# A change to a kernel

A Trainium2 kernel in Tile. Each change is traced through the code before it is run; then its result is given, and at the end why.

## The inputs

From the reference program:

~~~python
D_MODEL = 2048
BATCH = 1
SEQ = 256
DEPTH = 1
MEM_LEN = 256
RMS_EPS = 1e-6
A_HEADS = 12
A_HEAD_DIM = 128
A_WIDTH = A_HEADS * A_HEAD_DIM
MOBA_BLOCK = 256
MOBA_TOPK = 3
MOBA_Q_CHUNK = 32
REL_BUCKETS = 32
REL_MAX_DIST = 128
B_HEAD_DIM = 64
B_WIDTH = 1536
B_HEADS = B_WIDTH // B_HEAD_DIM
DECAY_LORA = max(32, int(round(1.8 * math.sqrt(D_MODEL) / 32)) * 32)
AAA_LORA = DECAY_LORA
LNX_EPS = 64e-5
C_HEADS = 4
C_HEAD_DIM = 256
C_WIDTH = C_HEADS * C_HEAD_DIM
N_BRANCHES = 3
IN_SPLITS = (3 * A_WIDTH, A_WIDTH, 3 * B_WIDTH, B_WIDTH, DECAY_LORA, AAA_LORA, C_WIDTH, C_WIDTH, N_BRANCHES * D_MODEL)
IN_WIDTH = sum(IN_SPLITS)
kernel_name = 'hybrid_moba_rwkv7_mem_block'
_first_inputs = setup_inputs
_narrow_inputs = setup_inputs
~~~

The reference program's inputs, by name, type and shape:

~~~text
x: float32 [1, 256, 2048]
mem: float32 [1, 256, 2048]
rel_bias: float32 [32, 12]
norm_g: float32 [1, 2048]
mem_norm_g: float32 [1, 2048]
w_in: float32 [1, 2048, 20672]
rw_mu_r: float32 [1, 1536]
rw_mu_k: float32 [1, 1536]
rw_mu_v: float32 [1, 1536]
rw_mu_w: float32 [1, 96]
rw_mu_a: float32 [1, 96]
rw_w0: float32 [1, 1536]
rw_w_decay2: float32 [1, 96, 1536]
rw_a0: float32 [1, 1536]
rw_w_aaa2: float32 [1, 96, 1536]
rw_k_k: float32 [1, 1536]
rw_k_a: float32 [1, 1536]
rw_r_k: float32 [1, 24, 64]
rw_lnx_w: float32 [1, 1536]
rw_lnx_b: float32 [1, 1536]
w_mem_kv: float32 [1, 2048, 2048]
w_proj_a: float32 [1, 1536, 2048]
w_proj_b: float32 [1, 1536, 2048]
w_proj_c: float32 [1, 1024, 2048]
w_out: float32 [1, 2048, 2048]
final_norm_g: float32 [2048]
~~~

## The kernel

This version passes the check below. Parts that the changes do not touch are left out, as marked.

~~~python
import math
from collections import deque
from contextlib import ExitStack
import numpy as np
import concourse.bass as bass
import concourse.tile as tile
from concourse import mybir
from concourse._compat import with_exitstack
FT = mybir.dt.float32
FR = mybir.dt.float32r
AF = mybir.ActivationFunctionType
OP = mybir.AluOpType
AX = mybir.AxisListType
T = 256
D = 2048
HA = 12
BW = 1536
NG = 6
KC = 4
CW = 256
NEG = -1.0e30
DECAY = -math.exp(-0.5)
def bucket_onehot():
    dist = 255 - np.arange(256)
    nf = np.maximum(dist, 16).astype(np.float32)
    large = 16 + (np.log(nf / np.float32(16)) / np.float32(math.log(8.0)) * np.float32(16)).astype(np.int32)
    b = np.where(dist < 16, dist, np.minimum(large, 31))
    return (np.arange(32)[:, None] == b[None, :]).astype(np.float32)
@with_exitstack
def tile_hybrid(ctx: ExitStack, tc: tile.TileContext, x, mem, rel_bias, norm_g, mem_norm_g, w_in,
# ... lines 31 to 34 left out
    const = ctx.enter_context(tc.tile_pool(name="const", bufs=1))
    big = ctx.enter_context(tc.tile_pool(name="big", bufs=1))
    wp = ctx.enter_context(tc.tile_pool(name="wp", bufs=1))
    stat = ctx.enter_context(tc.tile_pool(name="stat", bufs=2))
    psum = ctx.enter_context(tc.tile_pool(name="psum", bufs=1, space=bass.MemoryType.PSUM))
    dram = ctx.enter_context(tc.tile_pool(name="dram", bufs=1, space=bass.MemoryType.DRAM))
    ctx.enter_context(tc.manual_schedule())
    def ps_main():
        return psum.tile([128, 512], FT, name="pm", bufs=2)
    def ps_side():
        return psum.tile([128, 512], FT, name="psd", bufs=6)
    hT = big.tile([128, 16, 2, 256], FR, name="hT")
    ya = big.tile([128, 12, 256], FT, name="ya")
    yb = big.tile([128, 12, 256], FT, name="yb")
    p0 = ExitStack()
    xp = p0.enter_context(tc.tile_pool(name="xp", bufs=1))
    x_sb = xp.tile([128, 2, D], FT, name="x_sb")
    xv = x[0].rearrange("(t p) d -> p t d", p=128)
    for h in range(2):
        for t in range(2):
            cs = slice(h * D // 2, (h + 1) * D // 2)
            (nc.scalar if t else nc.sync).dma_start(x_sb[:, t, cs], xv[:, t, cs])
    ident = const.tile([128, 128], FT, name="ident")
    pool.memset(ident, 1.0)
    pool.affine_select(ident, ident, pattern=[[1, 128]], compare_op=OP.is_equal, fill=0.0,
                       base=0, channel_multiplier=-1)
    def flat(ap):
        n = 1
        for s in ap.shape:
            n *= s
        return bass.AP(tensor=ap.tensor, offset=ap.offset, ap=[[128, n // 128], [1, 128]])
    PC = {}
    def load_params(which, tag, eng):
        prow = xp.tile([128, 128], FT, name="prow" + tag)
        pool.memset(prow, 0.0)
        r0 = 0
        for nm, ap, n in which:
            if n:
                eng.dma_start(prow[r0:r0 + n, :], flat(ap))
            else:
                eng.dma_start(prow[r0:r0 + 1, 0:96], ap)
                n = 1
            PC[nm] = (tag, r0)
            r0 += n
        return prow
    par = {}
    def turn_params(prow, tag):
        p = ps_side()
        pe.transpose(p[:, 0:128], prow, ident)
        par[tag] = const.tile([128, 128], FT, name="par" + tag)
        dve.tensor_copy(par[tag], p[:, 0:128])
    def pcol(nm, i, n=128):
        tag, c = PC[nm]
        return par[tag][0:n, c + i:c + i + 1]
    prow1 = load_params((("g", norm_g, 16), ("mg", mem_norm_g, 16)), "1", nc.scalar)
    def rsqrt_a(ss, n, scale, eps, tag):
        v = stat.tile([128, n], FT, name="rs_v" + tag)
        dve.tensor_scalar(v, ss, scale, eps, op0=OP.mult, op1=OP.add)
        s = stat.tile([128, n], FT, name="rs_s" + tag)
        act.activation(s, v, AF.Sqrt)
        return v, s
    def rsqrt_b(v, s, n, tag):
        r = stat.tile([128, n], FT, name="rs_r" + tag)
        dve.reciprocal(r, s)
        dve.tensor_tensor(r, v, r, OP.mult)
        dve.tensor_tensor(s, s, r, OP.add)
        dve.tensor_scalar(s, s, 0.5, None, op0=OP.mult)
        dve.reciprocal(r, s)
        return r
    def norm_T(src, g_nm, dst, scr_pool, mid=None):
        ss = stat.tile([128, 2], FT, name="nt_ss")
        sp = stat.tile([128, 2, 2], FT, name="nt_sp")
        H = D // 2
        for h in range(2):
            for t in range(2):
                scr = scr_pool.tile([128, H], FT, name=f"nt_scr{t}")
                q = src[:, t, h * H:(h + 1) * H]
                if t:
                    dve.scalar_tensor_tensor(scr, q, 1.0, q, op0=OP.mult, op1=OP.mult, accum_out=sp[:, t, h:h + 1])
                else:
                    act.activation(scr, q, AF.Square, accum_out=sp[:, t, h:h + 1])
            if not mid:
                yield 1
        dve.tensor_reduce(ss, sp, AX.X, OP.add)
        v, s = rsqrt_a(ss, 2, 1.0 / D, 1e-6, "n")
        rstd = rsqrt_b(v, s, 2, "n")
        for h in range(2):
            cs = slice(h * H, (h + 1) * H)
            act.activation(src[:, 0, cs], src[:, 0, cs], AF.Copy, scale=rstd[:, 0:1])
            dve.tensor_scalar(src[:, 1, cs], src[:, 1, cs], rstd[:, 1:2], None, op0=OP.mult)
        if mid:
            mid()
        yield 1
        for k in range(0, 16, 4):
            ps = []
            for b in range(2):
                p = ps_side()
                pv = p.rearrange("p (a t c) -> p a t c", a=2, t=2)
                for a in range(2):
                    for t in range(2):
                        f = k + 2 * b + a
                        pe.transpose(pv[:, a, t], src[:, t, f * 128:(f + 1) * 128], ident)
                ps.append(p)
            for i in range(4):
                g = pcol(g_nm, k + i)
                q = ps[i // 2][:, (i % 2) * 256:(i % 2) * 256 + 256]
                act.activation(dst[:, k + i, 0], q, AF.Copy, scale=g)
                dve.scalar_tensor_tensor(dst[:, k + i, 1], q, g, dst[:, k + i, 0].bitcast(FT),
                                         op0=OP.mult, op1=OP.subtract)
            yield 1
    def split(dst, src):
        act.activation(dst[:, :, 0], src, AF.Copy)
        dve.tensor_tensor(dst[:, :, 1], src, dst[:, :, 0].bitcast(FT), OP.subtract)
    flags = {}
    lanes = []
    clock = [0]
    def add_lane(gen, rest=0):
        lanes.append([clock[0] + rest, gen])
    def later(rest, fn, *a):
        def g():
            fn(*a)
            yield 1
        add_lane(g(), rest)
    def step_lanes():
        clock[0] += 1
        for ln in list(lanes):
            if ln[0] > clock[0]:
                continue
            try:
                d = next(ln[1])
                ln[0] = clock[0] + (d or 1)
            except StopIteration:
                lanes.remove(ln)
    def force(*keys):
        n = 0
        while not all(k in flags for k in keys):
            step_lanes()
            n += 1
            assert n < 3000, (keys, "stuck")
        if n:
            print("forced", n, keys)
    def drain():
        n = 0
        while lanes:
            step_lanes()
            n += 1
            assert n < 3000, "stuck"
        if n:
            print("drained", n)
    def wait(*keys):
        while not all(k in flags for k in keys):
            yield 1
    class Job:
        def __init__(self, w, c0, n, kt, a, evac, mode="fm", m=128, before=None, pre=None):
            self.w, self.c0, self.n, self.kt, self.a = w, c0, n, kt, a
            self.evac, self.mode, self.m, self.before, self.pre = evac, mode, m, before, pre
    RAWA, SPA = 3, 2
    seq = []
    at = {"dma": 0, "split": 0}
    raws, wts = {}, {}
    def issue_dma():
        i = at["dma"]
        j, c = seq[i]
        r = wp.tile([128, KC, CW], FT, name="raw", bufs=RAWA)
        W = j.w.shape[-1]
        nc.sync.dma_start(r[:, :, 0:j.n], bass.AP(tensor=j.w.tensor, offset=j.w.offset + c * KC * 128 * W + j.c0,
                                                  ap=[[W, 128], [128 * W, KC], [1, j.n]]))
        raws[i] = r
        at["dma"] += 1
    def issue_split():
        i = at["split"]
        j, c = seq[i]
        w = wp.tile([128, KC, 2, CW], FR, name="wt", bufs=SPA + 1)
        r = raws.pop(i)
        act.activation(w[:, :, 0, 0:j.n], r[:, :, 0:j.n], AF.Copy)
        dve.tensor_tensor(w[:, :, 1, 0:j.n], r[:, :, 0:j.n], w[:, :, 0, 0:j.n].bitcast(FT), OP.subtract)
        wts[i] = w
        at["split"] += 1
    def prefetch(i):
        while True:
            if at["dma"] < len(seq) and at["dma"] - at["split"] < RAWA:
                issue_dma()
            elif at["split"] < min(at["dma"], i + SPA + 1):
                issue_split()
            else:
                break
    def issue_mm(i):
        j, c = seq[i]
        if c == 0:
            if j.before:
                j.before()
            j.ps = ps_main()
        if j.pre:
            j.pre(c)
        nch = j.kt // KC
        w = wts.pop(i)
        a = j.a() if callable(j.a) else j.a
        for f in range(2):
            o = j.ps[0:j.m, f * 256:(f + 1) * 256]
            for k in range(KC):
                kt = c * KC + k
                first = c == 0 and k == 0
                last = c == nch - 1 and k == KC - 1
                if j.mode == "fm":
                    wh = w[:, k, 0, f * j.m:(f + 1) * j.m]
                    wl = w[:, k, 1, f * j.m:(f + 1) * j.m]
                    ops = ((wh, a[:, kt, 0]), (wh, a[:, kt, 1]), (wl, a[:, kt, 0]))
                else:
                    ah = a[:, kt, 0, f * 128:(f + 1) * 128]
                    al = a[:, kt, 1, f * 128:(f + 1) * 128]
# ... lines 245 to 251 left out
    def two(p):
        return p.rearrange("p (a t) -> p a t", a=2)
    w_in2, wm2 = w_in[0], w_mem_kv[0]
    QA, KA, VA, ZA = 0, 1536, 3072, 4608
    RB, KB, VB, ZB = 6144, 7680, 9216, 10752
    LW, QC, ZC, GT = 12288, 12480, 13504, 14528
    E = {}
    p1 = ExitStack()
    def open_p1():
        nm = [0]
        rw = p1.enter_context(tc.tile_pool(name="rw", bufs=1))
        E["rw"] = rw
        for k, sh in (("GS", [128, 8, 4, 128]), ("XF", [128, 8, 128]), ("X64", [64, 8, 64]),
                      ("Z16", [128, 8, 32])):
            E[k] = rw.tile(sh, FT, name=k)
        pool.memset(E["GS"][64:128, :, :, 0:64], 0.0)
        for k in ("XF", "X64", "Z16"):
            pool.memset(E[k], 0.0)
        for k, n in (("lw", 97), ("la", 96)):
            E[k] = rw.tile([n, 256], FT, name=k + "_t")
    msk = const.tile([128, 2, 128], FT, name="msk")
    tri = const.tile([128, 130], FT, name="tri")
    ind = const.tile([128, 2], FT, name="ind")
    row16 = const.tile([128, 1], FT, name="row16")
    fd = dram.tile([HA, 128, 385], FT, name="fd")
    def consts_lane():
# ... lines 278 to 280 left out
        rb = xp.tile([32, HA], FT, name="rb")
        oh = xp.tile([32, 256], FT, name="oh")
# ... lines 283 to 296 left out
        fb = xp.tile([HA, 1, 385], FT, name="fb")
# ... lines 298 to 308 left out
    def shift_lerp(dst, ps, mu, done, m=128):
        rw = E["rw"]
        n = len(mu)
        raw = rw.tile([128, 2, 257], FT, name="lraw")
        pool.memset(raw[0:m, 0:n, 0:1], 0.0)
        act.activation(raw[0:m, 0:n, 1:257], ps, AF.Copy)
        d = rw.tile([128, 2, 256], FT, name="ld")
        pool.tensor_tensor(d[0:m, 0:n], raw[0:m, 0:n, 0:256], raw[0:m, 0:n, 1:257], OP.subtract)
        def fin():
            for i in range(n):
                dve.scalar_tensor_tensor(dst[i], d[0:m, i], mu[i], raw[0:m, i, 1:257], op0=OP.mult, op1=OP.add)
            done()
        later(2, fin)
    def lora_evac(ps):
        p0.close()
        open_p1()
        pool.memset(E["lw"][96:97, :], 1.0)
        def done():
            act.activation(E["lw"][0:96], E["lw"][0:96], AF.Tanh)
            flags["lora"] = True
        shift_lerp([E["lw"][0:96], E["la"]], two(ps)[0:96], [pcol("muw", 0, 96), pcol("mua", 0, 96)], done, m=96)
    St = {}
    def rkv_evac(g, nm, mu):
        def f(ps):
            if g:
                force(("rkv_free", g - 1))
            t = E["rw"].tile([128, 2, 256], FT, name=nm)
            St[nm, g] = t
            def done():
                flags[nm, g] = True
            shift_lerp([t[:, 0], t[:, 1]], two(ps), [pcol(mu, 2 * g), pcol(mu, 2 * g + 1)], done)
        return f
    def silu_evac(g, nm, free):
        def f(ps):
            if g:
                force((free, g - 1))
            z = E["rw"].tile([128, 2, 256], FT, name=nm)
            act.activation(z, two(ps), AF.Sigmoid)
            St[nm, g] = z
            def fin():
                dve.tensor_tensor(z, two(ps), z, OP.mult)
                flags[nm, g] = True
            later(1, fin)
        return f
    def keep_evac(nm, g):
        def f(ps):
            if g:
                force(("attn", g - 1))
            t = E["rw"].tile([128, 2, 256], FT, name=nm)
            act.activation(t, two(ps), AF.Copy)
            St[nm, g] = t
            flags[nm, g] = True
        return f
    def pairs_lane(g):
        rw = E["rw"]
        c0 = g * 256
        yield from wait("lora")
        if g:
            yield from wait(("decay_free", g - 1))
        wd = rw.tile([97, 256], FT, name="wd")
        wa = rw.tile([96, 256], FT, name="wa")
# ... lines 370 to 376 left out
        sg = rw.tile([128, 2, 256], FT, name="sg")
        act.activation(sg, two(p), AF.Tanh, scale=0.5)
        yield 1
        dve.tensor_scalar(sg, sg, 0.5, 0.5, op0=OP.mult, op1=OP.add)
        p = ps_side()
        av = rw.tile([128, 2, 256], FT, name="av")
        for q in range(2):
            pe.matmul(p[:, q * 256:(q + 1) * 256], wa[:, q * 128:(q + 1) * 128], E["la"], start=True, stop=True)
        for q in range(2):
            act.activation(av[:, q], p[:, q * 256:(q + 1) * 256], AF.Tanh, scale=0.5,
                           bias=pcol("a0", 2 * g + q))
        yield 1
        dve.tensor_scalar(av, av, 0.5, 0.5, op0=OP.mult, op1=OP.add)
        ep = rw.tile([128, 2, 2, 130], FT, name="ep")
        en = rw.tile([128, 2, 2, 130], FT, name="en")
# ... lines 392 to 398 left out
        yield 1
        yield from wait(("R", g), ("K", g))
        r, k = St.pop(("R", g)), St.pop(("K", g))
        kk = rw.tile([128, 2, 256], FT, name="kk")
        km = rw.tile([128, 2, 256], FT, name="km")
# ... lines 404 to 408 left out
        sq = rw.tile([128, 2, 256], FT, name="sg")
        act.activation(sq, kk, AF.Square)
        AR = rw.tile([128, 2, 2, 2, 128], FT, name="AR", bufs=2)
        tok = rw.tile([128, 2, 4, 128], FT, name="tok", bufs=2)
        nb = rw.tile([128, 2, 2, 2], FT, name="nb", bufs=2)
        bs = rw.tile([128, 2, 2, 2], FT, name="bs", bufs=2)
        esc = rw.tile([128, 2], FT, name="esc", bufs=2)
        def c2(t):
            return t.rearrange("p q (c j) -> p q c j", c=2)
# ... lines 418 to 423 left out
        if g:
            yield from wait(("gram", g - 1))
        yield 1
        Bf = rw.tile([128, 2, 2, 128], FT, name="Bf")
        Kf = rw.tile([128, 2, 2, 128], FT, name="Kf")
# ... lines 429 to 441 left out
        yield 1
        yield from wait(("V", g))
        v = St.pop(("V", g))
        for q in range(2):
# ... lines 446 to 458 left out
    def rw_lane(g, AR, Bf, Kf, tok, nb, bs, esc):
        rw, GS, XF, X64, Z16 = (E[k] for k in ("rw", "GS", "XF", "X64", "Z16"))
        if g:
            yield from wait(("state_free", g - 1))
        units = [(c * 4 + q * 2 + h, c, q, h) for c in range(2) for q in range(2) for h in range(2)]
        for u, c, q, h in units:
# ... lines 465 to 474 left out
            if h:
                yield 1
        flags["gram", g] = True
        d1 = dram.tile([4, 8, 32, 32], FT, name="d1", bufs=2)
        d2 = dram.tile([4, 8, 32, 32], FT, name="d2", bufs=2)
        for d in range(4):
            s = slice(32 * d, 32 * d + 32)
            nc.sync.dma_start(d1[d].rearrange("u s t -> s u t"), GS[s, :, 0, s])
        NB = rw.tile([32, 32, 32], FT, name="NB")
        X = rw.tile([32, 32, 32], FT, name="X")
        tmp = rw.tile([32, 2, 64], FT, name="fs_t")
# ... lines 486 to 490 left out
        def sub(t, off, *dims):
            return bass.AP(tensor=t.tensor, offset=t.offset + off, ap=[t.ap[0], [528, 2], *dims])
        for j in range(15):
            m, n = 15 - j, j + 1
            tv = tmp[:, :, 0:m * n].rearrange("p e (i c) -> p e i c", i=m)
            dve.tensor_tensor(tv, sub(NB, 32 * j + j + 1, [1, m], [0, n]), sub(X, 32 * j, [0, m], [1, n]), OP.mult)
            xs = sub(X, 32 * (j + 1), [32, m], [1, n])
            dve.tensor_tensor(xs, xs, tv, OP.add)
            if j in (4, 9):
                yield 1
        nc.sync.dma_start(d2.rearrange("d u i c -> (d u) i c"), X)
        yield 1
        XN = rw.tile([128, 8, 32], FT, name="XN")
        XT = rw.tile([128, 8, 32], FT, name="XT")
        D4 = [slice(32 * d, 32 * d + 32) for d in range(4)]
        for d in range(4):
            nc.sync.dma_start(XN[D4[d]], d2[d].rearrange("u i c -> i u c"))
# ... lines 508 to 511 left out
        for d, s in enumerate(D4):
            for u in range(8):
                pe.matmul(pv[s, u], GS[s, u, 0, s], XN[s, u, 0:16], start=True, stop=True,
                          tile_position=(32 * d, 32 * d))
        act.activation(Z16[:, :, 0:16], pv, AF.Copy, scale=row16)
        yield 1
        p = ps_side()
        pv = p[:, 0:256].rearrange("p (w u c) -> p w u c", w=2, u=8)
        for d, s in enumerate(D4):
            for u in range(8):
                pe.matmul(pv[s, 0, u], Z16[s, u], XT[s, u, 16:32], start=True, stop=True,
                          tile_position=(32 * d, 32 * d))
                pe.matmul(pv[s, 1, u], XT[s, u], Z16[s, u, 0:16], start=True, stop=True,
                          tile_position=(32 * d, 32 * d))
        dve.tensor_tensor(XT[:, :, 16:32], XT[:, :, 16:32], pv[:, 0], OP.add)
        dve.tensor_tensor(XN[:, :, 0:16], XN[:, :, 0:16], pv[:, 1], OP.add)
        yield 1
# ... lines 529 to 532 left out
        Z = rw.tile([128, 8, 32], FT, name="Z")
# ... lines 534 to 554 left out
        Z2 = rw.tile([128, 8, 64], FT, name="Z2")
# ... lines 556 to 567 left out
        Y = rw.tile([128, 8, 64], FT, name="Y")
        S = rw.tile([128, 2, 64], FT, name="S")
        hv = [(q, h) for q in range(2) for h in range(2)]
        def by_h(t):
            return t.rearrange("p (q h) v -> p h q v", h=2)
        for c in range(2):
            W = rw.tile([128, 2, 4, 64], FT, name="W")
# ... lines 575 to 599 left out
            for h in range(2):
                p = ps_side()
                pv = p[:, 0:128].rearrange("p (q v) -> p q v", q=2)
                rows = slice(64 * h, 64 * h + 64)
                for q in range(2):
                    i = q * 2 + h
# ... lines 606 to 609 left out
                    pe.matmul(pv[:, q], GS[:, u, 1], W[:, 1, i], start=False, stop=True)
                act.activation(by_h(Y[:, c * 4:c * 4 + 4])[:, h], pv, AF.Copy)
            yield 1
        flags["state_free", g] = True
        lnw = rw.tile([128, 2, 256], FT, name="lnw")
        for i, ap in enumerate((lnx_w, lnx_b)):
            pool.dma_start(lnw[:, i], bass.AP(tensor=ap.tensor, offset=ap.offset + g * 256, ap=[[0, 128], [1, 256]]))
        mean = rw.tile([128, 8], FT, name="gn_m")
        dve.tensor_reduce(mean, Y, AX.X, OP.add)
        dve.tensor_scalar(mean, mean, 1.0 / 64, None, op0=OP.mult)
        def b64(t):
            return t.rearrange("p (u o) -> p u o", o=1).to_broadcast([128, 8, 64])
        dve.tensor_tensor(Y, Y, b64(mean), OP.subtract)
        yield 1
        Yq = rw.tile([128, 8, 64], FT, name="Yq")
        act.activation(Yq, Y, AF.Square)
        yield 1
        var = rw.tile([128, 8], FT, name="gn_v")
        dve.tensor_reduce(var, Yq, AX.X, OP.add)
        sv, ssq = rsqrt_a(var, 8, 1.0 / 64, 64e-5, "g")
        yield 1
        rstd = rsqrt_b(sv, ssq, 8, "g")
        dve.tensor_tensor(Y, Y, b64(rstd), OP.mult)
        Yc = Y.rearrange("p (c x) v -> p c (x v)", c=2)
        for i, op in ((0, OP.mult), (1, OP.add)):
            pool.tensor_tensor(Yc, Yc, lnw[:, i:i + 1].to_broadcast([128, 2, 256]), op)
        for q in range(2):
            for c in range(2):
                dve.tensor_tensor(
                    Yq[:, c * 4 + 2 * q:c * 4 + 2 * q + 2], tok[:, q, c].rearrange("p (h v) -> p h v", h=2),
                    bs[:, q, c].rearrange("p (h o) -> p h o", o=1).to_broadcast([128, 2, 64]), OP.mult)
        yield 2
        dve.tensor_tensor(Y, Y, Yq, OP.add)
        flags["pair_free", g] = True
        yield 1
        yield from wait(("zsb", g))
        p = ps_side()
        pv = p.rearrange("p (q c t) -> p q c t", q=2, c=2)
# ... lines 648 to 650 left out
        dve.tensor_tensor(yb[:, 2 * g:2 * g + 2], two(p), St.pop(("zsb", g)), OP.mult)
        flags["rw", g] = True
        yield 1
    def attn_a(g):
        rw = E["rw"]
        bias = rw.tile([128, 2, 256], FT, name="bias")
        pool.dma_start(bias, bass.AP(tensor=fd.tensor, offset=fd.offset + 2 * g * 128 * 385 + 127,
                                     ap=[[384, 128], [128 * 385, 2], [1, 256]]))
        yield from wait(("qa", g), ("ka", g))
        q, k = St[("qa", g)], St[("ka", g)]
        p1_, p0_ = ps_side(), ps_side()
# ... lines 662 to 665 left out
        s = rw.tile([128, 2, 384], FT, name="as")
# ... lines 667 to 669 left out
        mx = rw.tile([128, 2, 2], FT, name="amx", bufs=2)
        sm = rw.tile([128, 2, 2], FT, name="asm", bufs=2)
# ... lines 672 to 675 left out
        for h in range(2):
            for i, sl in parts:
                act.activation(s[:, h, sl], s[:, h, sl], AF.Exp, bias=mx[:, i, h:h + 1], accum_out=sm[:, i, h:h + 1])
        yield 1
        dve.reciprocal(sm, sm)
        for h in range(2):
            for i, sl in parts:
                dve.tensor_scalar(s[:, h, sl], s[:, h, sl], sm[:, i, h:h + 1], None, op0=OP.mult)
        yield 1
        pT = rw.tile([128, 2, 384], FT, name="pT")
        for h in range(2):
            p = ps_side()
            for i, o in ((0, 256), (1, 0), (2, 128)):
                pe.transpose(p[:, i * 128:i * 128 + 128], s[:, h, o:o + 128], ident)
            act.activation(pT[:, h], p[:, 0:384], AF.Copy)
        yield 1
        yield from wait(("va", g), ("zsa", g))
        v = St[("va", g)]
        p = ps_side()
        for h in range(2):
            pe.matmul(p[:, h * 256:h * 256 + 256], v[:, 0, h * 128:h * 128 + 128], pT[:, h, 0:256],
                      start=True, stop=False, skip_group_check=True)
            pe.matmul(p[:, h * 256 + 128:h * 256 + 256], v[:, 1, h * 128:h * 128 + 128], pT[:, h, 256:384],
                      start=False, stop=True, skip_group_check=True)
        dve.tensor_tensor(ya[:, 2 * g:2 * g + 2], two(p), St[("zsa", g)], OP.mult)
        flags["attn", g] = True
        yield 1
    norm = norm_T(x_sb, "g", hT, xp, mid=lambda: (turn_params(prow1, "1"), prefetch(0)))
    def lora_pre(c):
        if c == 0:
            next(norm)
            add_lane(consts_lane())
        next(norm)
    jobs = [Job(w_in2, LW, 192, 16, hT, lora_evac, m=96, pre=lora_pre)]
    RJ, AJ = [], []
    for g in range(NG):
        c = g * 256
        RJ += [Job(w_in2, RB + c, 256, 16, hT, rkv_evac(g, "R", "mur"), before=(lambda g=g: add_lane(pairs_lane(g)))),
               Job(w_in2, KB + c, 256, 16, hT, rkv_evac(g, "K", "muk")),
               Job(w_in2, VB + c, 256, 16, hT, rkv_evac(g, "V", "muv")),
               Job(w_in2, ZB + c, 256, 16, hT, silu_evac(g, "zsb", "rw"))]
        AJ += [Job(w_in2, QA + c, 256, 16, hT, keep_evac("qa", g)),
               Job(w_in2, KA + c, 256, 16, hT, keep_evac("ka", g), before=(lambda g=g: add_lane(attn_a(g)))),
               Job(w_in2, ZA + c, 256, 16, hT, silu_evac(g, "zsa", "attn")),
               Job(w_in2, VA + c, 256, 16, hT, keep_evac("va", g), mode="tm")]
    for g in range(NG):
        r, a = RJ[4 * g:4 * g + 4], AJ[3 * g:3 * g + 3]
        jobs += [r[0], r[1], r[2], a[0], a[1], r[3], a[2]]
    jobs += AJ[3 * NG:]
    p2 = ExitStack()
    def open_p2():
        drain()
        p1.close()
        late = ctx.enter_context(tc.tile_pool(name="late", bufs=1))
        E["ycs"] = late.tile([128, 8, 2, 256], FR, name="ycs")
        cw = p2.enter_context(tc.tile_pool(name="cw", bufs=1))
        E["cw"] = cw
        E["mT"] = cw.tile([128, 16, 2, 256], FR, name="mT")
        for k in ("qc", "zc", "kmm"):
            E[k] = cw.tile([128, 8, 256], FT, name=k)
        E["vmm"] = cw.tile([128, 2, 1024], FT, name="vmm")
        m_sb = cw.tile([128, 2, D], FT, name="m_sb")
        nc.sync.dma_start(m_sb, mem[0].rearrange("(t p) d -> p t d", p=128))
        def mem_lane():
            yield 3
            yield from norm_T(m_sb, "mg", E["mT"], cw)
            flags["mT"] = True
        add_lane(mem_lane())
    def c_evac(k, i):
        def f(ps):
            act.activation(E[k][:, 2 * i:2 * i + 2], two(ps), AF.Copy)
            flags[k, i] = True
        return f
    def zc_evac(i):
        def f(ps):
            z = E["zc"][:, 2 * i:2 * i + 2]
            act.activation(z, two(ps), AF.Sigmoid)
            def fin():
                dve.tensor_tensor(z, two(ps), z, OP.mult)
                flags["zc", i] = True
            later(1, fin)
        return f
    def vm_evac(i):
        def f(ps):
            act.activation(E["vmm"][:, :, i * 256:i * 256 + 256], two(ps), AF.Copy)
            flags["vm", i] = True
        return f
    def attn_c(h):
        cw = E["cw"]
        qc, kmm, vmm, zc = (E[k] for k in ("qc", "kmm", "vmm", "zc"))
        yield from wait(("qc", h), ("kmm", h))
        p = ps_side()
        pv = p.rearrange("p (t m) -> p t m", t=2)
        for t in range(2):
            for d in range(2):
                pe.matmul(pv[:, t], qc[:, 2 * h + d, t * 128:t * 128 + 128], kmm[:, 2 * h + d], start=(d == 0),
                          stop=(d == 1))
        mx = cw.tile([128, 4], FT, name="cmx", bufs=2)
        s = cw.tile([128, 2, 256], FT, name="cs")
        dve.tensor_reduce(mx[:, 0:2], pv, AX.X, OP.max)
        dve.tensor_scalar(mx[:, 0:2], mx[:, 0:2], -1.0 / 16, None, op0=OP.mult)
        yield 1
        for t in range(2):
            act.activation(s[:, t], pv[:, t], AF.Exp, bias=mx[:, t:t + 1], scale=1.0 / 16,
                           accum_out=mx[:, 2 + t:3 + t])
        yield 1
        dve.reciprocal(mx[:, 2:4], mx[:, 2:4])
        for t in range(2):
            dve.tensor_scalar(s[:, t], s[:, t], mx[:, 2 + t:3 + t], None, op0=OP.mult)
        yield 1
        p = ps_side()
        pv = p.rearrange("p (k t q) -> p k t q", k=2, t=2)
        for k in range(2):
            for t in range(2):
                pe.transpose(pv[:, k, t], s[:, t, k * 128:k * 128 + 128], ident)
        pT = cw.tile([128, 2, 256], FT, name="cpT")
        act.activation(pT, two(p), AF.Copy)
        yield 1
        yield from wait(("vm", h))
        p = ps_side()
        pv = p.rearrange("p (d q) -> p d q", d=2)
        for d in range(2):
            for k in range(2):
                pe.matmul(pv[:, d], vmm[:, k, h * 256 + d * 128:h * 256 + d * 128 + 128], pT[:, k],
                          start=(k == 0), stop=(k == 1))
        yt = cw.tile([128, 2, 256], FT, name="yt")
        act.activation(yt, pv, AF.Copy)
        yield from wait(("zc", h))
        yield 1
        dve.tensor_tensor(yt, yt, zc[:, 2 * h:2 * h + 2], OP.mult)
        yield 1
        split(E["ycs"][:, 2 * h:2 * h + 2], yt)
        yield 1
    def attn_c_all():
        for h in range(4):
            yield from attn_c(h)
    jobs += [Job(w_in2, QC + 256 * i, 256, 16, hT, c_evac("qc", i), before=(open_p2 if i == 0 else None)) for i in range(4)]
    jobs += [Job(wm2, 256 * i, 256, 16, lambda: E["mT"], c_evac("kmm", i),
                 before=((lambda: (force("mT"), add_lane(attn_c_all()))) if i == 0 else None)) for i in range(4)]
    jobs += [Job(wm2, 1024 + 256 * i, 256, 16, lambda: E["mT"], vm_evac(i), mode="tm") for i in range(4)]
    jobs += [Job(w_in2, ZC + 256 * i, 256, 16, hT, zc_evac(i)) for i in range(4)]
    s3 = ExitStack()
    def open_p3():
        drain()
        p2.close()
        late2 = ctx.enter_context(tc.tile_pool(name="late2", bufs=1))
        E["mg"] = late2.tile([128, 16, 2, 256], FR, name="mg")
        p3 = s3.enter_context(tc.tile_pool(name="p3", bufs=1))
        E["p3"] = p3
        for nm, n in (("a", 12), ("b", 12)):
            E["y" + nm + "s"] = p3.tile([128, n, 2, 256], FR, name="y" + nm + "s")
        def split_lane():
            for nm, y in (("a", ya), ("b", yb)):
                for i in range(0, 12, 2):
                    split(E["y" + nm + "s"][:, i:i + 2], y[:, i:i + 2])
                    yield 1
                flags["y" + nm + "s"] = True
        add_lane(split_lane())
    gates = {}
    def gate_evac(nm):
        def f(ps):
            t = E["p3"].tile([128, 2, 256], FT, name="gt" + nm)
            act.activation(t, two(ps), AF.Sigmoid)
            gates[nm] = t
        return f
    def proj_evac(nm, c):
        def f(ps):
            g = gates[nm]
            dve.tensor_tensor(g, two(ps), g, OP.mult)
            if nm == "b":
                pool.tensor_tensor(g, g, gates["a"], OP.add)
            if nm == "c":
                dve.tensor_tensor(g, g, gates["b"], OP.add)
                split(E["mg"][:, 2 * c:2 * c + 2], g)
        return f
    wps = {"a": (w_proj_a[0], 12), "b": (w_proj_b[0], 12), "c": (w_proj_c[0], 8)}
    for c in range(8):
        for i, nm in enumerate("abc"):
            jobs.append(Job(w_in2, GT + i * D + c * 256, 256, 16, hT, gate_evac(nm),
                            before=(open_p3 if c == 0 and i == 0 else None)))
        for nm in "abc":
            w, kt = wps[nm]
            jobs.append(Job(w, c * 256, 256, kt, lambda nm=nm: E["y" + nm + "s"], proj_evac(nm, c),
                            before=((lambda nm=nm: force("y" + nm + "s")) if c == 0 and nm != "c" else None)))
    def open_p4():
        s3.close()
        p4 = ctx.enter_context(tc.tile_pool(name="p4", bufs=1))
        E["p4"] = p4
        E["xo"] = p4.tile([128, 2, D], FT, name="xo")
        E["xg"] = p4.tile([128, 2, D], FT, name="xg")
        E["sso"] = p4.tile([128, 2, 8], FT, name="sso")
        E["gfin"] = p4.tile([128, 1, D], FT, name="gfin")
        nc.sync.dma_start(E["xo"], xv)
        nc.scalar.dma_start(E["gfin"], bass.AP(tensor=final_norm_g.tensor, offset=final_norm_g.offset,
                                               ap=[[0, 128], [1, D]]))
    def out_evac(c):
        def f(ps):
            cs = slice(c * 256, c * 256 + 256)
            xo = E["xo"]
            dve.tensor_tensor(xo[:, :, cs], two(ps), xo[:, :, cs], OP.add)
            s = E["p4"].tile([128, 2, 256], FT, name="osq", bufs=2)
            for t in range(2):
                act.activation(s[:, t], xo[:, t, cs], AF.Square, accum_out=E["sso"][:, t, c:c + 1])
            (dve if c == 7 else pool).tensor_tensor(E["xg"][:, :, cs], xo[:, :, cs],
                                                    E["gfin"][:, :, cs].to_broadcast([128, 2, 256]), OP.mult)
        return f
    wo = w_out[0]
    jobs += [Job(wo, c * 256, 256, 16, lambda: E["mg"], out_evac(c), mode="tm", before=(open_p4 if c == 0 else None))
             for c in range(8)]
    for j in jobs:
        for c in range(j.kt // KC):
            seq.append((j, c))
    for _ in range(RAWA):
        issue_dma()
    for i in range(len(seq)):
        if i:
            prefetch(i)
        issue_mm(i)
        step_lanes()
    ss = stat.tile([128, 2], FT, name="o_ss")
    dve.tensor_reduce(ss, E["sso"], AX.X, OP.add)
    v, s = rsqrt_a(ss, 2, 1.0 / D, 1e-6, "n")
    rstd = rsqrt_b(v, s, 2, "n")
    ov = out[0].rearrange("(t p) d -> p t d", p=128)
    xo, xg = E["xo"], E["xg"]
    for q in range(2):
        cs = slice(q * 1024, q * 1024 + 1024)
        act.activation(xo[:, 0, cs], xg[:, 0, cs], AF.Copy, scale=rstd[:, 0:1])
        dve.tensor_scalar(xo[:, 1, cs], xg[:, 1, cs], rstd[:, 1:2], None, op0=OP.mult)
        nc.scalar.dma_start(ov[:, 0, cs], xo[:, 0, cs])
        nc.sync.dma_start(ov[:, 1, cs], xo[:, 1, cs])
_INS = ['x', 'mem', 'rel_bias', 'norm_g', 'mem_norm_g', 'w_in', 'rw_mu_r', 'rw_mu_k', 'rw_mu_v', 'rw_mu_w',
        'rw_mu_a', 'rw_w0', 'rw_w_decay2', 'rw_a0', 'rw_w_aaa2', 'rw_k_k', 'rw_k_a', 'rw_r_k', 'rw_lnx_w',
        'rw_lnx_b', 'w_mem_kv', 'w_proj_a', 'w_proj_b', 'w_proj_c', 'w_out', 'final_norm_g']
_OUTS = [((1, 256, 2048), 'float32')]
def kernel(**inputs):
    import numpy as _np
    import concourse.bacc as _bacc
    import concourse.tile as _tile
    from concourse import mybir as _mybir
    from concourse.bass_utils import run_bass_kernel_spmd as _run
    nc = _bacc.Bacc("TRN2", target_bir_lowering=False, num_devices=1)
    arrays, args = {}, []
    for name in _INS + ['onehot']:
        a = bucket_onehot() if name == 'onehot' else _np.ascontiguousarray(inputs[name])
        arrays[f"in_{name}_dram"] = a
        args.append(nc.dram_tensor(f"in_{name}_dram", a.shape, _mybir.dt.from_np(a.dtype), kind="ExternalInput").ap())
    for i, (shape, dtype) in enumerate(_OUTS):
        dt = _mybir.dt.from_np(_np.dtype(dtype))
        args.append(nc.dram_tensor(f"out_{i}_dram", shape, dt, kind="ExternalOutput").ap())
# ... lines 926 to 931 left out
~~~

## The check

Each version is built for the chip and then run in the instruction-level simulator with its race detector on. The run must end, and the outputs must be finite and agree with the reference within bounds. A version can fail by a data race, a semaphore race, a deadlock, NaN or inf, wrong values, a read of memory that it has not written, or a refusal by the build. The simulator fills memory that was never written with NaN and refuses most reads of bytes that still belong to an earlier tile. Tile gives a tile its slot at its first write; tiles of one tag take their slots in the order in which the code first writes them, while other ready work may be reordered; a deadlock over slots is found when the kernel is built.

## Change 1, to the kernel above

~~~diff
--- before.py
+++ after.py
@@ -58,6 +58,13 @@
     pool.memset(ident, 1.0)
     pool.affine_select(ident, ident, pattern=[[1, 128]], compare_op=OP.is_equal, fill=0.0,
                        base=0, channel_multiplier=-1)
+    epsc = const.tile([128, 2], FT, name="epsc")
+    pool.memset(epsc[:, 0:1], 1e-6)
+    pool.memset(epsc[:, 1:2], 64e-5)
+    warm = const.tile([128, 1], FT, name="warm")
+    def load_sqrt():
+        act.activation(warm, epsc[:, 0:1], AF.Sqrt)
+    load_sqrt()
     def flat(ap):
         n = 1
         for s in ap.shape:
@@ -88,35 +95,33 @@
         return par[tag][0:n, c + i:c + i + 1]
     prow1 = load_params((("g", norm_g, 16), ("mg", mem_norm_g, 16)), "1", nc.scalar)
     def rsqrt_a(ss, n, scale, eps, tag):
+        s = stat.tile([128, n], FT, name="rs_s" + tag)
+        act.activation(s, ss, AF.Sqrt, scale=scale, bias=epsc[:, eps:eps + 1])
         v = stat.tile([128, n], FT, name="rs_v" + tag)
-        dve.tensor_scalar(v, ss, scale, eps, op0=OP.mult, op1=OP.add)
-        s = stat.tile([128, n], FT, name="rs_s" + tag)
-        act.activation(s, v, AF.Sqrt)
+        dve.tensor_scalar(v, ss, scale, (1e-6, 64e-5)[eps], op0=OP.mult, op1=OP.add)
         return v, s
     def rsqrt_b(v, s, n, tag):
         r = stat.tile([128, n], FT, name="rs_r" + tag)
         dve.reciprocal(r, s)
-        dve.tensor_tensor(r, v, r, OP.mult)
-        dve.tensor_tensor(s, s, r, OP.add)
-        dve.tensor_scalar(s, s, 0.5, None, op0=OP.mult)
-        dve.reciprocal(r, s)
+        dve.tensor_tensor(s, r, r, OP.mult)
+        dve.scalar_tensor_tensor(s, s, -0.5, v, op0=OP.mult, op1=OP.mult)
+        dve.scalar_tensor_tensor(r, s, 1.5, r, op0=OP.add, op1=OP.mult)
         return r
-    def norm_T(src, g_nm, dst, scr_pool, mid=None):
+    def norm_T(src, g_nm, dst, scr, mid=None):
         ss = stat.tile([128, 2], FT, name="nt_ss")
         sp = stat.tile([128, 2, 2], FT, name="nt_sp")
         H = D // 2
         for h in range(2):
             for t in range(2):
-                scr = scr_pool.tile([128, H], FT, name=f"nt_scr{t}")
                 q = src[:, t, h * H:(h + 1) * H]
                 if t:
-                    dve.scalar_tensor_tensor(scr, q, 1.0, q, op0=OP.mult, op1=OP.mult, accum_out=sp[:, t, h:h + 1])
+                    dve.scalar_tensor_tensor(scr[:, t], q, 1.0, q, op0=OP.mult, op1=OP.mult, accum_out=sp[:, t, h:h + 1])
                 else:
-                    act.activation(scr, q, AF.Square, accum_out=sp[:, t, h:h + 1])
+                    act.activation(scr[:, t], q, AF.Square, accum_out=sp[:, t, h:h + 1])
             if not mid:
                 yield 1
         dve.tensor_reduce(ss, sp, AX.X, OP.add)
-        v, s = rsqrt_a(ss, 2, 1.0 / D, 1e-6, "n")
+        v, s = rsqrt_a(ss, 2, 1.0 / D, 0, "n")
         rstd = rsqrt_b(v, s, 2, "n")
         for h in range(2):
             cs = slice(h * H, (h + 1) * H)
@@ -214,7 +219,7 @@
         while True:
             if at["dma"] < len(seq) and at["dma"] - at["split"] < RAWA:
                 issue_dma()
-            elif at["split"] < min(at["dma"], i + SPA + 1):
+            elif at["split"] < min(at["dma"], i + SPA + 1, 2 * i + 1):
                 issue_split()
             else:
                 break
@@ -357,7 +362,7 @@
             t = E["rw"].tile([128, 2, 256], FT, name=nm)
             act.activation(t, two(ps), AF.Copy)
             St[nm, g] = t
-            flags[nm, g] = True
+            later(1, lambda: flags.update({(nm, g): True}))
         return f
     def pairs_lane(g):
         rw = E["rw"]
@@ -496,7 +501,7 @@
             dve.tensor_tensor(tv, sub(NB, 32 * j + j + 1, [1, m], [0, n]), sub(X, 32 * j, [0, m], [1, n]), OP.mult)
             xs = sub(X, 32 * (j + 1), [32, m], [1, n])
             dve.tensor_tensor(xs, xs, tv, OP.add)
-            if j in (4, 9):
+            if j % 3 == 2:
                 yield 1
         nc.sync.dma_start(d2.rearrange("d u i c -> (d u) i c"), X)
         yield 1
@@ -626,7 +631,7 @@
         yield 1
         var = rw.tile([128, 8], FT, name="gn_v")
         dve.tensor_reduce(var, Yq, AX.X, OP.add)
-        sv, ssq = rsqrt_a(var, 8, 1.0 / 64, 64e-5, "g")
+        sv, ssq = rsqrt_a(var, 8, 1.0 / 64, 1, "g")
         yield 1
         rstd = rsqrt_b(sv, ssq, 8, "g")
         dve.tensor_tensor(Y, Y, b64(rstd), OP.mult)
@@ -700,7 +705,7 @@
         dve.tensor_tensor(ya[:, 2 * g:2 * g + 2], two(p), St[("zsa", g)], OP.mult)
         flags["attn", g] = True
         yield 1
-    norm = norm_T(x_sb, "g", hT, xp, mid=lambda: (turn_params(prow1, "1"), prefetch(0)))
+    norm = norm_T(x_sb, "g", hT, xp.tile([128, 2, D // 2], FT, name="nt_scr"), mid=lambda: (turn_params(prow1, "1"), issue_split()))
     def lora_pre(c):
         if c == 0:
             next(norm)
@@ -720,7 +725,7 @@
                Job(w_in2, VA + c, 256, 16, hT, keep_evac("va", g), mode="tm")]
     for g in range(NG):
         r, a = RJ[4 * g:4 * g + 4], AJ[3 * g:3 * g + 3]
-        jobs += [r[0], r[1], r[2], a[0], a[1], r[3], a[2]]
+        jobs += [r[0], r[1], r[2], a[0], a[1], a[2], r[3]]
     jobs += AJ[3 * NG:]
     p2 = ExitStack()
     def open_p2():
@@ -738,13 +743,13 @@
         nc.sync.dma_start(m_sb, mem[0].rearrange("(t p) d -> p t d", p=128))
         def mem_lane():
             yield 3
-            yield from norm_T(m_sb, "mg", E["mT"], cw)
+            yield from norm_T(m_sb, "mg", E["mT"], E["vmm"])
             flags["mT"] = True
         add_lane(mem_lane())
     def c_evac(k, i):
         def f(ps):
             act.activation(E[k][:, 2 * i:2 * i + 2], two(ps), AF.Copy)
-            flags[k, i] = True
+            later(1, lambda: flags.update({(k, i): True}))
         return f
     def zc_evac(i):
         def f(ps):
@@ -758,7 +763,7 @@
     def vm_evac(i):
         def f(ps):
             act.activation(E["vmm"][:, :, i * 256:i * 256 + 256], two(ps), AF.Copy)
-            flags["vm", i] = True
+            later(1, lambda: flags.update({("vm", i): True}))
         return f
     def attn_c(h):
         cw = E["cw"]
@@ -771,7 +776,7 @@
                 pe.matmul(pv[:, t], qc[:, 2 * h + d, t * 128:t * 128 + 128], kmm[:, 2 * h + d], start=(d == 0),
                           stop=(d == 1))
         mx = cw.tile([128, 4], FT, name="cmx", bufs=2)
-        s = cw.tile([128, 2, 256], FT, name="cs")
+        s = cw.tile([128, 2, 256], FT, name="cs", bufs=2)
         dve.tensor_reduce(mx[:, 0:2], pv, AX.X, OP.max)
         dve.tensor_scalar(mx[:, 0:2], mx[:, 0:2], -1.0 / 16, None, op0=OP.mult)
         yield 1
@@ -788,7 +793,7 @@
         for k in range(2):
             for t in range(2):
                 pe.transpose(pv[:, k, t], s[:, t, k * 128:k * 128 + 128], ident)
-        pT = cw.tile([128, 2, 256], FT, name="cpT")
+        pT = cw.tile([128, 2, 256], FT, name="cpT", bufs=2)
         act.activation(pT, two(p), AF.Copy)
         yield 1
         yield from wait(("vm", h))
@@ -798,7 +803,7 @@
             for k in range(2):
                 pe.matmul(pv[:, d], vmm[:, k, h * 256 + d * 128:h * 256 + d * 128 + 128], pT[:, k],
                           start=(k == 0), stop=(k == 1))
-        yt = cw.tile([128, 2, 256], FT, name="yt")
+        yt = cw.tile([128, 2, 256], FT, name="yt", bufs=2)
         act.activation(yt, pv, AF.Copy)
         yield from wait(("zc", h))
         yield 1
@@ -806,12 +811,9 @@
         yield 1
         split(E["ycs"][:, 2 * h:2 * h + 2], yt)
         yield 1
-    def attn_c_all():
-        for h in range(4):
-            yield from attn_c(h)
     jobs += [Job(w_in2, QC + 256 * i, 256, 16, hT, c_evac("qc", i), before=(open_p2 if i == 0 else None)) for i in range(4)]
     jobs += [Job(wm2, 256 * i, 256, 16, lambda: E["mT"], c_evac("kmm", i),
-                 before=((lambda: (force("mT"), add_lane(attn_c_all()))) if i == 0 else None)) for i in range(4)]
+                 before=((lambda: (force("mT"), [add_lane(attn_c(h)) for h in range(4)])) if i == 0 else None)) for i in range(4)]
     jobs += [Job(wm2, 1024 + 256 * i, 256, 16, lambda: E["mT"], vm_evac(i), mode="tm") for i in range(4)]
     jobs += [Job(w_in2, ZC + 256 * i, 256, 16, hT, zc_evac(i)) for i in range(4)]
     s3 = ExitStack()
@@ -845,8 +847,11 @@
             if nm == "b":
                 pool.tensor_tensor(g, g, gates["a"], OP.add)
             if nm == "c":
-                dve.tensor_tensor(g, g, gates["b"], OP.add)
-                split(E["mg"][:, 2 * c:2 * c + 2], g)
+                m = E["mg"][:, 2 * c:2 * c + 2]
+                gb = gates["b"]
+                later(1, lambda: dve.tensor_tensor(g, g, gb, OP.add))
+                later(2, lambda: act.activation(m[:, :, 0], g, AF.Copy))
+                later(3, lambda: dve.tensor_tensor(m[:, :, 1], g, m[:, :, 0].bitcast(FT), OP.subtract))
         return f
     wps = {"a": (w_proj_a[0], 12), "b": (w_proj_b[0], 12), "c": (w_proj_c[0], 8)}
     for c in range(8):
@@ -861,6 +866,7 @@
         s3.close()
         p4 = ctx.enter_context(tc.tile_pool(name="p4", bufs=1))
         E["p4"] = p4
+        load_sqrt()
         E["xo"] = p4.tile([128, 2, D], FT, name="xo")
         E["xg"] = p4.tile([128, 2, D], FT, name="xg")
         E["sso"] = p4.tile([128, 2, 8], FT, name="sso")
@@ -868,6 +874,10 @@
         nc.sync.dma_start(E["xo"], xv)
         nc.scalar.dma_start(E["gfin"], bass.AP(tensor=final_norm_g.tensor, offset=final_norm_g.offset,
                                                ap=[[0, 128], [1, D]]))
+    def by_g(c):
+        cs = slice(c * 256, c * 256 + 256)
+        pool.tensor_tensor(E["xg"][:, :, cs], E["xo"][:, :, cs],
+                           E["gfin"][:, :, cs].to_broadcast([128, 2, 256]), OP.mult)
     def out_evac(c):
         def f(ps):
             cs = slice(c * 256, c * 256 + 256)
@@ -875,9 +885,13 @@
             dve.tensor_tensor(xo[:, :, cs], two(ps), xo[:, :, cs], OP.add)
             s = E["p4"].tile([128, 2, 256], FT, name="osq", bufs=2)
             for t in range(2):
-                act.activation(s[:, t], xo[:, t, cs], AF.Square, accum_out=E["sso"][:, t, c:c + 1])
-            (dve if c == 7 else pool).tensor_tensor(E["xg"][:, :, cs], xo[:, :, cs],
-                                                    E["gfin"][:, :, cs].to_broadcast([128, 2, 256]), OP.mult)
+                if c == 7 and t:
+                    dve.scalar_tensor_tensor(s[:, t], xo[:, t, cs], 1.0, xo[:, t, cs], op0=OP.mult, op1=OP.mult,
+                                             accum_out=E["sso"][:, t, c:c + 1])
+                else:
+                    act.activation(s[:, t], xo[:, t, cs], AF.Square, accum_out=E["sso"][:, t, c:c + 1])
+            if c < 7:
+                by_g(c)
         return f
     wo = w_out[0]
     jobs += [Job(wo, c * 256, 256, 16, lambda: E["mg"], out_evac(c), mode="tm", before=(open_p4 if c == 0 else None))
@@ -894,10 +908,11 @@
         step_lanes()
     ss = stat.tile([128, 2], FT, name="o_ss")
     dve.tensor_reduce(ss, E["sso"], AX.X, OP.add)
-    v, s = rsqrt_a(ss, 2, 1.0 / D, 1e-6, "n")
+    v, s = rsqrt_a(ss, 2, 1.0 / D, 0, "n")
     rstd = rsqrt_b(v, s, 2, "n")
     ov = out[0].rearrange("(t p) d -> p t d", p=128)
     xo, xg = E["xo"], E["xg"]
+    by_g(7)
     for q in range(2):
         cs = slice(q * 1024, q * 1024 + 1024)
         act.activation(xo[:, 0, cs], xg[:, 0, cs], AF.Copy, scale=rstd[:, 0:1])
~~~

### Trace

1. The hunks in order.
   - `epsc` and `warm` are new const tiles, and `load_sqrt()` is a ScalarE Sqrt into `warm`.
   - `rsqrt_a` runs Sqrt straight from `ss`, and `rsqrt_b` becomes a Newton step. `eps` becomes an index.
   - `norm_T` takes a ready scratch tile.
   - The split limit becomes `min(..., 2*i+1)`.
   - Flags in `keep_evac`, `c_evac` and `vm_evac` are set by `later(1)`.
   - The triangular loop yields at `j % 3 == 2`.
   - `mid` calls one `issue_split()`.
   - The jobs `r[3]` and `a[2]` swap.
   - The mem norm uses `E["vmm"]` as scratch.
   - `cs`, `cpT` and `yt` get `bufs=2`, and four separate `attn_c` lanes replace `attn_c_all`.
   - The proj "c" merge is delayed by `later(1..3)`.
   - `open_p4` adds `load_sqrt()`; `by_g` and the c==7 square on VectorE are new.

2. Do the new constants exist before use? `pool.memset(epsc[:, 0:1], 1e-6)` and the memset of column 1 precede the first Sqrt. The bias is a [128,1] SBUF operand, which the Trainium skill's ScalarE page allows. `warm` is only written. Closed.

3. Is the Newton step right? With r = 1/s, `s` becomes r², then -0.5·r²·v, then r·(1.5 - 0.5·v·r²). That is the standard refinement of 1/sqrt(v). `v` uses `(1e-6, 64e-5)[eps]`, and the calls pass 0, 1 and 0, which match the old values. Closed.

4. Scratch: `scr[:, t]` is [128,1024] in both uses, since `vmm` is [128,2,1024]. The first `vm_evac` follows `force("mT")`, so the squares come earlier in program order. The WAW dependencies are tracked on the tile. Closed.

5. Does the split limit starve `issue_mm`? At i=0 `mid` splits entry 0, and `prefetch(0)` is never called. At i=1 the limit is min(dma, 4, 3), so entries 1 and 2 are split. At i=2 it is min(dma, 5, 5). Three `wt` slots hold entries i..i+2. `wts.pop(i)` always finds its key.

6. The job swap: for g=0 the order is R, K, V, qa0, ka0, za0, zb0. For g=1 the slice is va0, qa1, ka1. `qa1` forces `("attn", 0)`, which needs va0 and zsa0, and both are issued earlier. zb(g) forces `("rw", g-1)`, whose zsb is earlier. `force` steps the lanes, so a flag set by `later` arrives. The extra yields (5 instead of 2) lengthen `rw_lane` only before `state_free`; `Y` of g+1 is first written many steps after it. Parts of `pairs_lane` are left out, but nothing printed in it depends on the swap. Closed.

7. The four `attn_c` lanes: how many `cpT` tiles are live together? Count steps from kmm0's first chunk as 0; each job has 16/4 = 4 chunks.
   - kmm0's evac falls in step 3. Its `later` lane sits behind the attn lanes in `lanes`, so lane 0 sees the flag at step 4.
   - Lane 0: scores at 4, Exp at 5, reciprocal at 6, transposes and the `cpT` write at 7, then `wait(("vm", 0))`.
   - Lane 1: kmm1's evac is in step 7, its start at 8, its `cpT` write at 11.
   - Lane 2: kmm2's evac is in step 11, its start at 12, its `cpT` write at 15.
   - Lane 3 writes its `cpT` at 19.
   - vm0 occupies steps 16 to 19 and its evac is in 19, so lane 0 reads its `cpT` in matmuls at step 20.
   
   The third `cpT` write, at step 15, needs a slot out of two. Slot 0 belongs to lane 0 until the step 20 matmuls, and slot 1 belongs to lane 1 until step 24.

8. Can ScalarE reach the release? `act.activation(pT, two(p), AF.Copy)` of lane 2 waits for lane 0's `pe.matmul(pv[:, d], vmm[...], pT[:, k])`. That matmul reads `vmm`, which is written by `act.activation(E["vmm"]...)` of vm0 at step 19, on the same engine and behind the step 15 copy. The Trainium skill's PSUM page describes the ScalarE queue as strict FIFO. The weight splits for vm0's later chunks are also `act.activation` calls behind that copy. The cycle is ScalarE copy, TensorE matmul, ScalarE vmm evacuation, ScalarE copy.

9. Could the scheduler lift the vmm evacuation above the blocked copy? The kernel enters `tc.manual_schedule()`, and its `force` calls before single-buffer tiles are written for an emission order that stands. If ready work could still move, the copy might be delayed and the cycle would dissolve. The printed code points to the order being kept, with some doubt.

10. `yt` under the same clock: lane 0 writes it at 20, lane 1 at 24, lane 2 at 28. Lane 0's last reads, in `split`, come after zc0. zc0 is issued in steps 32 to 35, so they come at about 38. The third `yt` write on ScalarE waits for a ScalarE read emitted about ten steps later. This is a second cycle of the same kind, on one engine. `cs` and `cmx` are free of it: lane 0's last use of `cs` is at 7, and the third `cs` is written at 13. In the old code one lane ran the heads in turn, so each wait on vm or zc held back the next head's allocation. That ordering left with `attn_c_all`.

11. The delayed merge: for c=7 the evac is in step i, `later(1)` runs in step i, `later(2)` in i+1 and `later(3)` in i+2. `open_p4` runs in `issue_mm(i+1)` and does `s3.close()` with no `drain()`, so `gtc` is read after its pool closes. `p3` holds `yas` and `ybs`, 24576 bytes each, before the gate tiles, so if laid out in that order `gtc` begins at or beyond byte 49152. `p4` takes 16384·2 + 64 + 8192 + 4096 = 45120 bytes, so the bytes may not overlap. The outcome depends on the builder and is only possible. `mg` chunks 14 and 15 are read at i+4, after both writes.

12. The output tail: `by_g(7)` precedes the final scaling in program order, and the c==7 VectorE square writes its own `sso` column. Both operands are legal SBUF operands.

13. Weighing: the `cpT` cycle comes first in the program, the `yt` cycle next, and the closed pool read is last and uncertain. The forecast is a slot deadlock at build time. The remaining doubt is whether emission order is binding.

Verdict before the run: it deadlocks (chance of passing: 14 in 100).

### Result

The version deadlocked.

~~~text
DeadlockException: Deadlock detected!
Tile cpT_10509 (needed by I-10510, InstActivation from kernel.py::797) is waiting for a slot of tag 'cpT' (without tag= or offset=, a tile's tag is its name) of pool 'cw' (bufs=2); all of that tag's slots are held by cpT_10231, cpT_10370.
Tile raw_10514 (needed by I-10515, InstDMACopy from kernel.py::205) is waiting for a slot of tag 'raw' (without tag= or offset=, a tile's tag is its name) of pool 'wp' (bufs=3); all of that tag's slots are held by raw_10414, raw_10445, raw_10477.
If the tiles on a line above must be live at the same time, raise bufs= for their tag or give some of them another tag.
[cut]
~~~

## Trying a fix

Step 7 found this fault and step 10 its `yt` twin: cpT_10509, line 797, is the third `cpT` write, and cpT_10231 and cpT_10370 hold both slots. Head h must wait for head h-2. Step 11's deferred work past `s3.close()` gets a drain.

~~~diff
--- before.py
+++ after.py
@@ -789,4 +789,6 @@
             dve.tensor_scalar(s[:, t], s[:, t], mx[:, 2 + t:3 + t], None, op0=OP.mult)
         yield 1
+        if h > 1:
+            yield from wait(("yc", h - 2))
         p = ps_side()
         pv = p.rearrange("p (k t q) -> p k t q", k=2, t=2)
@@ -811,4 +813,5 @@
         yield 1
         split(E["ycs"][:, 2 * h:2 * h + 2], yt)
+        flags["yc", h] = True
         yield 1
     jobs += [Job(w_in2, QC + 256 * i, 256, 16, hT, c_evac("qc", i), before=(open_p2 if i == 0 else None)) for i in range(4)]
@@ -864,4 +867,5 @@
                             before=((lambda nm=nm: force("y" + nm + "s")) if c == 0 and nm != "c" else None)))
     def open_p4():
+        drain()
         s3.close()
         p4 = ctx.enter_context(tc.tile_pool(name="p4", bufs=1))
~~~

Heads 2 and 3 now write `cpT` and `yt` only after the code has emitted every use by heads 0 and 1. They may hold the two `cs` slots meanwhile, but no fifth `cs` is written. `drain()` in `open_p3` still ends all lanes, and no bytes are added. The new `drain()` runs the merge before its pool closes. Left-out lines and phases that the deadlock hid remain the risk, a modest one. Chance of passing: 85 in 100.

The patched version passed the check.

The run confirms that gating head h on head h-2 removes the slot cycles; the patched version was not run on a chip. In the forecast, "by heads 0 and 1" holds pairwise: head 2 waits only for head 0, head 3 only for head 1. The gate orders `cpT` more than needed, since head 0's slot is free after the step 20 matmuls. One gate before `cpT` on the matmuls of head h-2 and another before `yt` on `("yc", h - 2)` would ask for less; that form was not run. The `drain()` in `open_p4` was not tested alone.

## Why change 1 failed

The message shows the third `cpT` tile waiting while two earlier ones hold both slots. A holder keeps its slot until its last use, which for head 0 is in the step 20 matmuls that read `pT`. The `raw` tile in the second line waits behind the same copy, because the weight splits that read the held `raw` tiles also need ScalarE. That ScalarE's instructions keep the written order here comes from `tc.manual_schedule()`. Before the change one lane ran the heads in turn, so even one slot sufficed.

On a chip. The build stops while the instructions are being ordered, so no program exists and nothing reaches a chip.

The trace in hindsight. The forecast of a slot deadlock was right. Steps 7 and 8 decided it. The result settles step 9's doubt: the scheduler did not lift the evacuation past the copy. Step 6 leaned on left-out lines of `pairs_lane`. The `yt` cycle of step 10 is real by the same count but was not run alone; the patched version removes it with the same gate, because head 0's `split` is emitted before head 2 goes on. The closed-pool access of step 11 was not run either: the patched version drains the lanes before `s3.close()`, so whether the check would have objected stays open.

To carry over. When one sequential lane is split into concurrent lanes, count for each tag the tiles written before the first holder's last use. If they outnumber the slots, check whether that use, or anything it waits for directly or through other engines, is queued behind the blocked write.
